# A change to a kernel

A Trainium2 kernel in raw Bass. Each change is traced through the code before it is run; then its result is given, and at the end why.

## The inputs

From the reference program:

~~~python
D_MODEL = 1024
BATCH = 1
SEQ = 256
DEPTH = 2
HEAD_DIM = 64
SB_HEADS = (3 * D_MODEL) // (8 * HEAD_DIM)
FOX_HEADS = (3 * D_MODEL) // (8 * HEAD_DIM)
SB_DIM = SB_HEADS * HEAD_DIM
FOX_DIM = FOX_HEADS * HEAD_DIM
POOL_WINDOWS = (2, 4, 8, 16)
POOL_DIM = D_MODEL // 4
POOL_GROUP = POOL_DIM // len(POOL_WINDOWS)
MIX_DIM = SB_DIM + FOX_DIM + POOL_DIM
SPLIT_POINTS = [SB_DIM, 2 * SB_DIM, 3 * SB_DIM,
                3 * SB_DIM + FOX_DIM, 3 * SB_DIM + 2 * FOX_DIM, 3 * SB_DIM + 3 * FOX_DIM,
                3 * SB_DIM + 3 * FOX_DIM + FOX_HEADS]
C_IN = 3 * SB_DIM + 3 * FOX_DIM + FOX_HEADS + POOL_DIM
Q_BLOCK = 128
MEM_LEN = 256
XA_HEADS = 4
XA_HEAD_DIM = D_MODEL // XA_HEADS
D_FF = ((8 * D_MODEL // 3 + 255) // 256) * 256
N_EXPERTS = 8
TOP_K = 2
MOE_BLOCK = 256
N_DENSE = (DEPTH + 1) // 2
N_MOE = DEPTH // 2
EPS = 1e-6
kernel_name = 'hymba_sb_fox_pool_moe_trunk'
_drawn_inputs = setup_inputs
def setup_inputs(seed: int = 0) -> dict:
    key = jax.random.key(seed)
    ks = jax.random.split(key, 26)
    f32 = jnp.float32
    def nrm(k, shape, fan_in):
        return jax.random.normal(k, shape, f32) * (fan_in ** -0.5)
    def gain(k, shape):
        return 1.0 + 0.05 * jax.random.normal(k, shape, f32)
    return {
        'x': jax.random.normal(ks[0], (BATCH, SEQ, D_MODEL), f32),
        'mem': jax.random.normal(ks[1], (BATCH, MEM_LEN, D_MODEL), f32),
        'mix_norm_pre': gain(ks[2], (DEPTH, D_MODEL)),
        'mix_norm_post': gain(ks[3], (DEPTH, D_MODEL)),
        'w_in': nrm(ks[4], (DEPTH, D_MODEL, C_IN), D_MODEL),
        'b_forget': 2.0 + 0.5 * jax.random.normal(ks[5], (DEPTH, FOX_HEADS), f32),
        'pool_w': nrm(ks[6], (DEPTH, len(POOL_WINDOWS), POOL_GROUP, POOL_GROUP), POOL_GROUP),
        'pool_scale': 1.0 + 0.1 * jax.random.normal(ks[7], (DEPTH, POOL_DIM), f32),
        'w_out': nrm(ks[8], (DEPTH, MIX_DIM, D_MODEL), MIX_DIM),
        'xa_norm_pre': gain(ks[9], (DEPTH, D_MODEL)),
        'xa_norm_post': gain(ks[10], (DEPTH, D_MODEL)),
        'mem_norm': gain(ks[11], (DEPTH, D_MODEL)),
        'xa_wq': nrm(ks[12], (DEPTH, D_MODEL, D_MODEL), D_MODEL),
        'xa_wkv': nrm(ks[13], (DEPTH, D_MODEL, 2 * D_MODEL), D_MODEL),
        'xa_wo': nrm(ks[14], (DEPTH, D_MODEL, D_MODEL), D_MODEL),
        'ffn_norm_pre': gain(ks[15], (DEPTH, D_MODEL)),
        'ffn_norm_post': gain(ks[16], (DEPTH, D_MODEL)),
        'dense_w_gate': nrm(ks[17], (N_DENSE, D_MODEL, D_FF), D_MODEL),
        'dense_w_up': nrm(ks[18], (N_DENSE, D_MODEL, D_FF), D_MODEL),
        'dense_w_down': nrm(ks[19], (N_DENSE, D_FF, D_MODEL), D_FF),
        'router_w': nrm(ks[20], (N_MOE, D_MODEL, N_EXPERTS), D_MODEL),
        'moe_w_gate': nrm(ks[21], (N_MOE, N_EXPERTS, D_MODEL, D_FF), D_MODEL),
        'moe_w_up': nrm(ks[22], (N_MOE, N_EXPERTS, D_MODEL, D_FF), D_MODEL),
        'moe_w_down': nrm(ks[23], (N_MOE, N_EXPERTS, D_FF, D_MODEL), D_FF),
    }
def setup_inputs(seed=0):
    import zlib
    import numpy as np
    out = dict(_drawn_inputs(seed))
    spreads = {}
    factors = {}
    for name, (base, spread) in spreads.items():
        noise = np.random.default_rng([zlib.crc32(name.encode()), seed]).standard_normal(out[name].shape)
        drawn = base * np.exp(spread * noise) if base else spread * noise
        out[name] = __import__('jax').numpy.asarray(drawn.astype(out[name].dtype))
    for name, factor in factors.items():
        out[name] = (out[name] * factor).astype(out[name].dtype)
    return out
~~~

## The kernel

This version passes the check below. Parts that the changes do not touch are left out, as marked.

~~~python
from contextlib import ExitStack, nullcontext
import numpy as np
import concourse.bass as bass
from concourse import mybir
ALU = mybir.AluOpType
ACT = mybir.ActivationFunctionType
AX_X = mybir.AxisListType.X
F32 = mybir.dt.float32
F32R = mybir.dt.float32r
I32 = mybir.dt.int32
U32 = mybir.dt.uint32
P = 128
D = 1024
SEQ = 256
DEPTH = 2
KT = D // P
# ... lines 17 to 31 left out
HALF = 512
BANKS = 8
# ... lines 34 to 45 left out
HALVES = 4
HALF_PIECE = PIECE // 2
WIDE = 2 * FFC
WIDE_STEPS = 6
GROUPS = 4
UNITS = ((1, 0, 6), (0, 0, 3), (3, 0, 6), (0, 3, 6), (2, 0, 6), (6, 0, 6), (5, 0, 3), (4, 0, 6), (5, 3, 6), (7, 0, 6))
COUNT_UNITS = len(UNITS)
# ... lines 53 to 91 left out
C_MOE = (DEPTH - 1) * (PIECES + MIXER) + PIECES
TOTAL = C_MOE + MIXER * EXPERTS
def of_step(s):
    return 2 if s < WIDE_STEPS - 1 else 1
def in_stream():
    order = []
    for u, (_, start, stop) in enumerate(UNITS):
# ... lines 99 to 105 left out
STREAM = in_stream()
PLACE_OF = {what: C_MOE + n for n, what in enumerate(STREAM)}
PIECES_BEFORE = [sum(what[0] < u for what in STREAM) for u in range(COUNT_UNITS + 1)]
assert len(STREAM) == MIXER * EXPERTS
def piece(u, kind, s, i=0):
    return PLACE_OF[u, kind, s, i]
# ... lines 112 to 115 left out
def rows_at(u, s, where):
    _, start, stop = UNITS[u]
# ... lines 118 to 134 left out
        at = slice(n * FFC, (n + 1) * FFC)
# ... lines 136 to 172 left out
def build(nc, a, out, consts_dram):
    with ExitStack() as ctx:
        def sb(name, shape, dt=F32):
            return ctx.enter_context(nc.sbuf_tensor(name, shape, dt))
        def sem(name):
            return ctx.enter_context(nc.semaphore(name))
        banks = ctx.enter_context(nc.psum_tensor("banks", [P, BANKS, HALF], F32))
# ... lines 180 to 216 left out
        with ExitStack() as as_parts:
            share_parts = as_parts.enter_context(nc.sbuf_tensor("share_parts", [P, 4096], F32R))
        after_heads = sb("after_heads", [P, 4096])
        with ExitStack() as as_low:
            rows_low = as_low.enter_context(nc.sbuf_tensor("rows_low", [P, 2, KT, SEQ], F32R))
        token_rows = sb("token_rows", [P, 2, KT, SEQ])
        rows_high = sb("rows_high", [P, KT, P], F32R)
        piece_high = sb("piece_high", [P, HALVES, HALF_PIECE], F32R)
# ... lines 225 to 271 left out
        y_high = view(share_parts, 0, 2, D)
# ... lines 273 to 315 left out
        gate_slot = view(small, 204, 2)
# ... lines 317 to 348 left out
        fox_scored, fox_masked, fox_exp, fox_prob, fox_turned, fox_pt, fox_out, fox_high, fox_mix = (
            sem(f"fox_{n}") for n in ("scored", "masked", "exp", "prob", "turned", "pt", "out", "high", "mix"))
        sb_scored, sb_soft, sb_kept, sb_summed, sb_logw, sb_wt, sb_out, sb_high, sb_mix = (
            sem(f"sb_{n}") for n in ("scored", "soft", "kept", "summed", "logw", "wt", "out", "high", "mix"))
        xa_scored, xa_max, xa_exp, xa_prob, xa_turned, xa_pt, xa_out, xa_high, xa_mix = (
            sem(f"xa_{n}") for n in ("scored", "max", "exp", "prob", "turned", "pt", "out", "high", "mix"))
# ... lines 355 to 365 left out
        rest_done, half_done = sem("rest_done"), sem("half_done")
        half_high, half_low = sem("half_high"), sem("half_low")
        rows_high_ready, rows_low_ready = sem("rows_high_ready"), sem("rows_low_ready")
# ... lines 369 to 374 stand in the diff
        chosen_ready = sem("chosen_ready")
        rank_full, rank_ready = sem("rank_full"), sem("rank_ready")
        place_ready, place_rows_ready = sem("place_ready"), sem("place_rows_ready")
        gathered, x_ready = sem("gathered"), sem("x_ready")
        spread_full, spread_ready = sem("spread_full"), sem("spread_ready")
        sum_full, sum_added = sem("sum_full"), sem("sum_added")
# ... lines 381 to 385 left out
        def wait_moved(eng, n):
            for who, moved in enumerate((tile_act, tile_dve)):
# ... lines 388 to 390 left out
        def highs_before(n):
            names = [None] + DEPTH * [name for name, _ in ORDER]
# ... lines 393 to 415 left out
        def split_tile(layer, stage, i):
            src = banks[:, tile(layer, stage, i) % BANKS, :]
            if stage == "pool":
                g, d = G_POOL + 2 * layer + i, 2 * PAIRS + i
                return [(mix_high[:, d, :], src[:, 0:SEQ], gcols[:, g:g + 1], mix_low[:, d, :])]
            parts = []
            for j in range(2):
                d = 2 * i + j
                g = GAIN_OF[stage] + KT * layer + d
                high, low = (mix_high, mix_low) if stage == "xaT" else (x_high, x_low)
                parts.append((high[:, d, :], src[:, j * SEQ:(j + 1) * SEQ], gcols[:, g:g + 1], low[:, d, :]))
            return parts
        def plain_tile(move, layer, stage, i):
            src = banks[:, tile(layer, stage, i) % BANKS, 0:SEQ]
            cols = slice(i // 2 * FFC, (i // 2 + 1) * FFC)
            if stage == "f":
                return move(forget[0:HEADS, 0, :], src[0:HEADS, :])
            if stage == "u":
                return move(u_pad[:, i, PAD:], src)
            if stage == "fqk":
                for h in (2 * (i % PAIRS), 2 * (i % PAIRS) + 1):
                    ins = move((fox_q if i < PAIRS else fox_k)[own_rows(h), h, :], src[own_rows(h), :],
                               HD ** -0.5 if i < PAIRS else 1.0)
                return ins
            if stage == "sqk":
                return move(qkT[:, 2 * PAIRS + i, :], src, HD ** -0.5 if i < PAIRS else 1.0)
            if stage == "xk":
                return move(xkT[:, i, :], src)
            if stage == "xq":
                return move(xqT[:, i, :], src, XHD ** -0.5)
# ... lines 446 to 449 left out
            return move(dst[:, i % 2, cols], src)
        c_moe = C_MOE
        def width(s):
            return of_step(s) * FFC
        def blocks_per_step(s):
            return width(s) // P
        def wait_mixed(eng, c):
            eng.wait_ge(mixed, MIXER + (c - c_moe + 1))
# ... lines 458 to 463 left out
        def turned_of(s):
            return view(banks[:, 7, :], 0, GROUPS, P)[:, 0:2 * of_step(s), :]
        def turned_wide(s):
            both = banks[:, 4:6, :].rearrange("p a b -> p (a b)")
            return view(both, 0, GROUPS, SEQ)[:, 0:2 * of_step(s), :]
        def halves_at(e, s):
            at = 2 if is_last(e, s) else 0
            return range(at, at + of_step(s))
        def columns_at(e, s):
            return slice(P, 2 * P) if is_last(e, s) else slice(0, P)
        def rows_bank(groups):
            return 7 if groups < GROUPS else 6
        def count_of(eng, e):
            return eng.value_load(count_i[0:1, UNITS[e][0]:UNITS[e][0] + 1], min_val=0, max_val=SEQ)
        def experts(eng, name, do):
            for e in range(COUNT_UNITS):
# ... lines 480 to 486 left out
                else:
                    eng.br_cond(tokens < MOST[here - 1] + 1, f"{name}_under{here}_{e}", f"{name}_at{here}_{e}")
                    with nc.body(f"{name}_at{here}_{e}", valid_engines=[eng.engine]):
                        eng.br_cond(tokens < MOST[here] + 1, f"{name}_class{here}_{e}", f"{name}_over{here}_{e}")
                with nc.body(f"{name}_class{here}_{e}", valid_engines=[eng.engine]):
# ... lines 492 to 494 left out
        def other_classes(eng, name, do):
            for e in range(COUNT_UNITS):
                tokens, here, before = counts[name][e], STRAIGHT.get(e, 1), chosen_in[name][e]
                def choose(label, classes):
                    with nc.body(f"{name}_{label}_{e}", parent=before, valid_engines=[eng.engine]):
                        if len(classes) == 1:
                            eng.br(f"{name}_class{classes[0]}_{e}")
                            return
                        rest = "_".join(str(groups) for groups in classes[1:])
                        eng.br_cond(tokens < MOST[classes[0]] + 1, f"{name}_class{classes[0]}_{e}", f"{name}_of{rest}_{e}")
                    choose(f"of{rest}", classes[1:])
                if here > 0:
                    choose(f"under{here}", list(range(0, here)))
                choose(f"over{here}", list(range(here + 1, GROUPS + 1)))
                for groups in range(0, GROUPS + 1):
                    if groups != here:
                        with nc.body(f"{name}_class{groups}_{e}", parent=before, valid_engines=[eng.engine]):
# ... lines 512 to 517 left out
        def decay_rows(h, at):
            first_row = HD - HD * (h % 2) + at
            return slice(first_row, first_row + HEADS)
        def head_bank(layer, b):
# ... lines 522 to 534 stand in the diff
            if groups == 3:
                return banks[:, 6, 3 * P + block:3 * P + block + 1]
            return banks[:, 7, SEQ + block:SEQ + block + 1]
        more_from = c_moe + RAW
# ... lines 539 to 549 left out
        def half_number(c, half):
            return 2 * (c - c_moe) + half
        def halves(e, kind, s):
            return [(piece(e, kind, s, i), half) for i in range(of_step(s)) for half in range(2)]
# ... lines 554 to 561 stand in the diff
            return raw_at(c)[:, half * HALF_PIECE:(half + 1) * HALF_PIECE]
        h_last = view(raw_at(TOTAL), 0, TT, D)
        gpost_last = raw_at(TOTAL + 1)[:, 0:D]
# ... lines 565 to 573 left out
        def _(sp):
# ... lines 575 to 590 left out
            def load(c, r=0, n=None):
# ... lines 592 to 599 left out
                elif RAW <= c < more_from:
                    sp.wait_ge(low_ready, r * RAW + (c - RAW + 1))
                src = a["pieces"][bass.ds(n + c, 1), :, :].rearrange("o p n -> p (o n)") if n is not None else a["pieces"][c]
                sp.dma_start(raw_at(c), src).then_inc(raw_in[slot(c)], 16)
# ... lines 604 to 635 left out
        def _(pool):
# ... lines 637 to 652 left out
            for layer in range(DEPTH):
# ... lines 654 to 666 left out
                for c in range(2):
                    u = u_pad[:, c, :]
                    end = PAD + SEQ
                    def wider(dst, src, shift):
                        lo = 2 * shift - 1
                        chain(pool.tensor_tensor(dst[:, lo:end], src[:, lo:end], src[:, lo - shift:end - shift], ALU.add))
# ... lines 673 to 677 left out
                    for half, src in enumerate((run_a, run_b)):
                        rows = slice(64 * half, 64 * half + 64)
                        chain(pool.tensor_tensor(pool_r[rows, c, :], src[rows, PAD:end], inv_count[rows, c, :], ALU.mult))
# ... lines 681 to 694 left out
            def places_of_rows(e):
                n = UNITS[e][0]
                pool.wait_ge(spread_full, e)
                for t in range(TT):
# ... lines 699 to 702 left out
                    for i, again in enumerate(rank_again):
# ... lines 704 to 719 left out
        def _(act):
# ... lines 721 to 725 left out
            def move(out_, in_, scale=1.0):
                return act.activation(out_, in_, ACT.Copy, scale=scale)
# ... lines 728 to 761 left out
            def take(layer, stage, i):
                n = tile(layer, stage, i)
                if splits(layer, stage):
                    act.wait_ge(tile_full, n + 1)
                    for dst, src, gain, _ in split_tile(layer, stage, i):
                        ins = move(dst, src, gain)
                    ins.then_inc(tile_high, 1)
                elif stage in NORMED:
                    act.wait_ge(tile_full, n + 1)
                    rms_part(norm(layer, 2 * NORMED.index(stage) + 1), i % 2, i // 2, 4, banks[:, n % BANKS, 0:FFC])
                elif MOVER[n] == 0:
# ... lines 773 to 801 left out
            def head_front(layer, i):
# ... lines 803 to 809 left out
                for t, cols in enumerate((slice(0, P), slice(P, TRI))):
# ... lines 811 to 898 left out
            def expert(e, groups):
                blocks, bank = blocks_of(groups), rows_bank(groups)
                def take_silu(s):
                    wait_mixed(act, piece(e, "gate", s, of_step(s) - 1))
# ... lines 903 to 905 left out
                    elif groups == 1:
                        ins = act.activation(inner[s % 2][:, 0:width(s) // 2], banks[:, 4, 0:width(s) // 2], ACT.Silu)
                    elif groups < GROUPS:
# ... lines 909 to 912 left out
                def take_spread(at):
                    act.wait_ge(spread_full, e + 1)
                    for block in range(blocks):
                        move(gate_slot[:, block:block + 1], gate_column(groups, block))
                    move(spread[:, 0:blocks, :].rearrange("p a b -> p (a b)"),
                         banks[:, at, 0:blocks * SEQ]).then_inc(spread_ready, 1)
                start, stop = UNITS[e][1:]
                last = stop - 1
                def next_rows(s, where):
                    what = rows_at(e, s, where)
                    if what == "spread":
                        take_spread(5 if groups == 3 and where == "mid" else bank)
                    elif what is not None:
                        take_rows(e + 1, what, bank)
# ... lines 927 to 941 stand in the diff
                        else:
                            act.wait_ge(half_done, c - 2 - c_moe + 1)
                    if half == 0:
# ... lines 945 to 949 left out
                def take_last_turned():
                    act.wait_ge(hidden_turned, step_at(e, last) + 1)
                    if of_step(last) == 2:
                        move(turned_parts[:, 0, 0:2, :], turned_of(last)[:, 0:2, :]).then_inc(first_high, 1)
                    else:
                        move(turned_parts[:, 0, 0:2, :], turned_of(last)).then_inc(turned_high, 1)
                        act.nop().then_inc(first_high, 1)
                def take_rest_turned():
                    act.wait_ge(first_turned, e + 1)
                    wait_mixed(act, piece(e, "down", last - 1, 1))
                    move(turned_parts[:, 0, 2:4, :], turned_of(last)[:, 2:4, :]).then_inc(turned_high, 1)
                def split_expert():
# ... lines 962 to 969 left out
                    for s in range(start, stop):
                        ups = halves(e, "up", s)
                        downs = halves(e, "down", s - 1) if s > start else []
# ... lines 973 to 987 left out
                        next_rows(s, "out")
                    take_last_turned()
                    next_rows(last, "mid")
# ... lines 991 to 996 stand in the diff
                        make_high(c, half)
                    take_output()
                if groups == 3:
                    return split_expert()
                act.nop().then_inc(rest_silu, stop - start)
                act.nop().then_inc(turned_high, stop - start)
                act.nop().then_inc(half_high, 2 * (PIECES_BEFORE[e + 1] - PIECES_BEFORE[e]))
                act.nop().then_inc(rows_high_ready, 1)
                act.nop().then_inc(first_high, 1)
                for s in range(start, stop):
# ... lines 1007 to 1012 stand in the diff
            for layer in range(DEPTH):
                pre(layer, 0)
                if layer == 0:
                    split(0, 0)
                    act.wait_ge(vectors_in, 16)
                    act.nop().then_inc(tile_act, 1)
# ... lines 1019 to 1095 left out
        def _(dve):
# ... lines 1097 to 1104 left out
            def normed(n, t, dst, src):
                return dve.tensor_scalar(dst[:, t, :], src[:, t, :], inv_rms(n, t), None, ALU.mult)
# ... lines 1107 to 1109 left out
            def give_gain(dst, src, at, post=gpost):
                return dve.tensor_tensor(dst, src, post[:, at], ALU.mult)
# ... lines 1112 to 1114 left out
            def move(out_, in_, scale=1.0):
                return dve.tensor_scalar(out_, in_, scale, None, ALU.mult)
            def low(out_, in_, high, gain=None):
                if gain is None:
                    return dve.tensor_tensor(out_, in_, plain(high), ALU.subtract)
                return dve.scalar_tensor_tensor(out=out_, in0=in_, scalar=gain, in1=plain(high), op0=ALU.mult,
                                                op1=ALU.subtract)
            def split(layer, c, r=0):
                dve.wait_ge(high_ready, r * RAW + (c + 1))
                low(low_at(c), raw_at(c), high_at(c)).then_inc(low_ready, 1)
            def take(layer, stage, i):
                n = tile(layer, stage, i)
                if splits(layer, stage):
                    dve.wait_ge(tile_high, highs_before(n) + 1)
                    for high, src, gain, dst in split_tile(layer, stage, i):
                        ins = low(dst, src, high, gain)
                    ins.then_inc(tile_dve, 1)
                elif stage in NORMED:
# ... lines 1133 to 1140 left out
                elif MOVER[n] == 1:
# ... lines 1142 to 1173 left out
            def head_front(layer, i):
# ... lines 1175 to 1178 left out
                for t, cols in enumerate((slice(0, P), slice(P, TRI))):
# ... lines 1180 to 1190 left out
                for t, cols in enumerate((slice(0, P), slice(P, TRI))):
# ... lines 1192 to 1194 left out
            def heads(layer):
                for i in range(1, HEADS + 2):
# ... lines 1197 to 1205 left out
                    if i >= 2 and i % 2 == 1:
                        pair = (i - 3) // 2
                        dve.wait_ge(sb_high, PAIRS * layer + pair + 1)
                        low(mix_low[:, pair, :], head_bank(layer, 7)[:, 0:SEQ], mix_high[:, pair, :]).then_inc(sb_mix, 1)
                        dve.wait_ge(fox_high, PAIRS * layer + pair + 1)
                        low(mix_low[:, PAIRS + pair, :], head_bank(layer, 6)[:, 0:SEQ],
# ... lines 1212 to 1225 left out
            def xa_heads(layer):
                for i in range(2, XH + 2):
# ... lines 1228 to 1232 left out
                    low(mix_low[:, both, :].rearrange("p a b -> p (a b)"), cross_bank(layer, 4 + j % 2),
# ... lines 1234 to 1241 left out
            def take_hidden(n, last=False):
                dve.wait_ge(hT_half, n + 1)
                high, dst = hT_last if last else (hT_high, hT_low)
                low(dst, hidden, high).then_inc(hT_ready, 1)
# ... lines 1246 to 1261 left out
            def take_output(layer, c):
                dve.wait_ge(gpost_in, 16 * (3 * layer + 3))
                before = parts_before(layer, "y")
                for t in range(TT):
# ... lines 1266 to 1269 left out
                    for hh in (1, 0):
                        at = slice(hh * HALF, (hh + 1) * HALF)
# ... lines 1272 to 1289 left out
            def add_share(e, i):
                t, hh = i // 2, i % 2
                dve.wait_ge(sum_full, e * 4 + (i + 1))
                dst = res[:, t, hh * HALF:(hh + 1) * HALF]
# ... lines 1294 to 1297 left out
            def expert(e, groups):
                blocks = blocks_of(groups)
                def multiply(s):
                    dve.wait_ge(silu_ready, step_at(e, s) + 1)
                    wait_mixed(dve, piece(e, "up", s, of_step(s) - 1))
# ... lines 1303 to 1305 left out
                    elif groups == 1:
                        some, up = inner[s % 2][:, 0:width(s) // 2], banks[:, 5, 0:width(s) // 2]
                    elif groups < GROUPS:
# ... lines 1309 to 1312 left out
                def take_turned(s):
# ... lines 1314 to 1317 left out
                    elif groups == 1:
                        parts = halves_at(e, s)
                        ins = move(turned[:, parts[0]:parts[-1] + 1, 0:P], turned_of(s)[:, 0:len(parts), :])
                    elif groups == 2:
                        ins = move(turned[:, 0:2 * of_step(s), columns_at(e, s)], turned_of(s))
                    elif groups == 3:
                        dve.wait_ge(turned_high, step_of(e, s) + 1)
                        some = slice(0, blocks_per_step(s))
                        ins = low(turned_parts[:, 1, some, :], turned_of(s), turned_parts[:, 0, some, :])
                    else:
                        ins = move(turned[:, 0:2 * of_step(s), :], turned_wide(s))
                    ins.then_inc(hT_ready, 1)
# ... lines 1330 to 1338 stand in the diff
                            add_share(e - 1, i)
                def take_last_turned():
                    if of_step(last) == 2:
                        dve.wait_ge(first_high, e + 1)
                        low(turned_parts[:, 1, 0:2, :], turned_of(last)[:, 0:2, :],
                            turned_parts[:, 0, 0:2, :]).then_inc(first_turned, 1)
                    else:
                        take_turned(last)
                        dve.nop().then_inc(first_turned, 1)
                def take_rest_turned():
                    dve.wait_ge(turned_high, step_of(e, last) + 1)
                    low(turned_parts[:, 1, 2:4, :], turned_of(last)[:, 2:4, :], turned_parts[:, 0, 2:4, :]).then_inc(hT_ready, 1)
                def multiply_rest(s):
                    dve.wait_ge(rest_silu, step_of(e, s) + 1)
                    used = slice(0, QUARTER * blocks_per_step(s))
                    rest = inner_rest[s % 2][used, :]
                    dve.tensor_tensor(rest, rest, banks[used, 6, P:2 * P], ALU.mult).then_inc(rest_hidden, 1)
# ... lines 1356 to 1359 left out
                def make_low(c, half):
                    dve.wait_ge(half_high, half_number(c, half) + 1)
                    if half == 0:
                        dve.wait_ge(rest_done, c - c_moe + 1)
                    low(low_half(c, half), raw_half(c, half), high_half(c, half)).then_inc(half_low, 1)
                def split_expert():
                    dve.wait_ge(rows_high_ready, e + 1)
                    low(rows_low[:, e % 2, :, 0:P], token_rows[:, e % 2, :, 0:P], rows_high[:, :, :]).then_inc(rows_low_ready, 1)
                    for c, half in halves(e, "gate", start):
                        make_low(c, half)
                    for s in range(start, stop):
                        ups = halves(e, "up", s)
                        downs = halves(e, "down", s - 1) if s > start else []
# ... lines 1373 to 1377 left out
                        else:
                            add_shares((0, 1))
# ... lines 1380 to 1386 left out
                        else:
                            add_shares((2, 3))
                        if s < last:
                            for c, half in halves(e, "gate", s + 1):
                                make_low(c, half)
                    take_last_turned()
# ... lines 1393 to 1398 stand in the diff
                        make_low(c, half)
                    take_output()
                if groups == 3:
                    return split_expert()
                dve.nop().then_inc(rest_hidden, stop - start)
                dve.nop().then_inc(rest_ready, stop - start)
                dve.nop().then_inc(half_low, 2 * (PIECES_BEFORE[e + 1] - PIECES_BEFORE[e]))
                dve.nop().then_inc(rows_low_ready, 1)
                dve.nop().then_inc(first_turned, 1)
# ... lines 1408 to 1422 stand in the diff
                                         op0=ALU.mult, op1=ALU.mult).then_inc(row_gained, 1)
            def low_rows(pair):
                at = slice(pair * SEQ, (pair + 1) * SEQ)
                dve.wait_ge(row_high, TT)
                low(xn_low[:, :, at], xn[:, :, at], xn_high[:, :, at]).then_inc(row_low, 1)
            def route():
# ... lines 1429 to 1452 left out
                low_rows(0)
# ... lines 1454 to 1457 left out
                for pair in range(1, ROW_PAIRS):
                    low_rows(pair)
# ... lines 1460 to 1489 left out
            for layer in range(DEPTH):
# ... lines 1491 to 1498 left out
                low(f_low, w_forget[:, layer, :, :], f_high).then_inc(forget_low, 1)
# ... lines 1500 to 1568 left out
        def _(pe):
# ... lines 1570 to 1736 left out
            def down(c, at, n, begin=False, halves=False):
# ... lines 1738 to 1740 left out
                for b in range(TT):
                    for hh in range(2):
                        for j in range(FPS):
                            ins = product(banks[:, 2 * b + hh, :],
                                          parts(hT_last if halves else (hT_high, hT_low), every, j, slice(b * P, (b + 1) * P)),
                                          parts(wt, every, j, slice(hh * HALF, (hh + 1) * HALF)),
# ... lines 1747 to 1750 left out
            def step(c, at, n, begin=False):
                gate_or_up(c, at, 0, before=n)
                gate_or_up(c + 1, (at + 1) % SPLIT, 1, before=n)
                down(c + 2, (at + 2) % SPLIT, n - 1, begin)
            def gather(e, pair, bank):
                pe.wait_ge(place_ready, TT * (e + 1))
                for d in (2 * pair, 2 * pair + 1):
                    for h, part in enumerate((xn_high, xn_low)):
                        for t in range(TT):
                            ins = pe.matmul(banks[:, bank, d % 2 * SEQ:(d % 2 + 1) * SEQ], part[:, t, d * P:(d + 1) * P],
                                            place[:, t, :], start=(h == 0 and t == 0), stop=(h == 1 and t == TT - 1),
                                            skip_group_check=True)
                ins.then_inc(gathered, 1)
# ... lines 1764 to 1769 stand in the diff
                        for m in range(blocks):
                            for n, part in enumerate((y_high, y_low(e))):
                                ins = pe.matmul(banks[:, i, :], spread[:, m, t * P:(t + 1) * P],
                                                part[:, m, hh * HALF:(hh + 1) * HALF], start=(m == 0 and n == 0),
                                                stop=(m == blocks - 1 and n == 1))
                        ins.then_inc(sum_full, 1)
                with pe.If(counts["pe"][e] < P + 1):
                    add(1)
                with pe.Else():
                    add(2)
            def expert(e, groups):
                blocks, bank = blocks_of(groups), rows_bank(groups)
# ... lines 1782 to 1785 left out
                def wait_first_rows(i):
                    pe.wait_ge(x_ready, i + 1)
                    pe.wait_ge(x_by_dve, i + 1)
                    if i:
                        pe.nop().then_inc(x_ready, len(FIRST_BY_DVE))
                def plain_product(dst, stay, move, start, stop):
                    return pe.matmul(dst, stay, move, start=start, stop=stop, skip_group_check=True)
                def columns(half, s):
                    kind, dst = ("gate", "up")[half], banks[:, 4 + half, :]
                    per, w = KT // of_step(s), width(s)
                    for i in range(of_step(s)):
                        c = piece(e, kind, s, i)
# ... lines 1798 to 1801 left out
                        for k in range(per):
                            first, last = i == 0 and k == 0, i == of_step(s) - 1 and k == per - 1
# ... lines 1804 to 1807 left out
                            elif groups == 1:
# ... lines 1809 to 1812 left out
                            elif groups == 2:
                                ins = plain_product(dst[:, 0:w], x[:, i * per + k, 0:P], wt[:, k, :], first, last)
                            else:
                                for b in range(blocks):
# ... lines 1817 to 1819 left out
                def rest_columns(half, s):
                    kind, per = ("gate", "up")[half], KT // of_step(s)
                    for i in range(of_step(s)):
                        c = piece(e, kind, s, i)
# ... lines 1824 to 1827 left out
                        for k in range(per):
                            for q in range(blocks_per_step(s)):
                                ins = plain_product(banks[q * QUARTER:(q + 1) * QUARTER, 6, half * P:(half + 1) * P],
                                                    x[:, i * per + k, P:P + QUARTER], wt[:, k, q * P:(q + 1) * P],
                                                    i == 0 and k == 0, i == of_step(s) - 1 and k == per - 1)
                        ins.then_inc(rest_done, 1)
                def count_half(ins, half):
                    ins.then_inc(mixed if half else half_done, 1)
                def split_columns(which, s):
                    kind, dst = ("gate", "up")[which], banks[:, 4 + which, 0:width(s)]
                    per = KT // of_step(s) // 2
                    at = 0
                    for c, half in halves(e, kind, s):
                        pe.wait_ge(half_low, half_number(c, half) + 1)
                        w_h, w_l = (view(t, 0, per, width(s)) for t in (high_half(c, half), low_half(c, half)))
                        for k in range(per):
                            ins = product(dst, (rows_high[:, at, :], rows_low[:, e % 2, at, 0:P]), (w_h[:, k, :], w_l[:, k, :]),
# ... lines 1845 to 1847 left out
                def split_outputs(s, of=None, ready=True):
# ... lines 1849 to 1852 left out
                    for i in range(of_step(s)) if of is None else of:
                        c = piece(e, "down", s, i)
                        for j in range(FPS):
                            pe.wait_ge(half_low, half_number(c, j) + 1)
                            w_h, w_l = high_half(c, j), low_half(c, j)
                            for hh in range(2):
                                half = slice(hh * HALF, (hh + 1) * HALF)
# ... lines 1860 to 1862 left out
                def turn(s):
                    pe.wait_ge(hidden_ready, step_at(e, s) + 1)
                    if groups == GROUPS:
                        for b in range(blocks):
# ... lines 1867 to 1869 left out
                    else:
                        for j in range((1, of_step(s))[groups] if groups < 2 else blocks_per_step(s)):
# ... lines 1872 to 1876 left out
                def outputs(s, of=None):
# ... lines 1878 to 1880 left out
                    for i in range(of_step(s)) if of is None else of:
                        c = piece(e, "down", s, i)
# ... lines 1883 to 1885 left out
                        for hh in range(2):
                            half = slice(hh * HALF, (hh + 1) * HALF)
                            if groups == 1:
                                for j in range(FPS):
                                    own = slice(j * HALF_BLOCK, (j + 1) * HALF_BLOCK)
                                    at = halves_at(e, s)
                                    if of_step(s) == 2:
# ... lines 1893 to 1896 left out
                            elif groups == 2:
# ... lines 1898 to 1900 left out
                            else:
                                for b in range(blocks):
# ... lines 1903 to 1906 left out
                def quarter_outputs(s, of=range(2)):
# ... lines 1908 to 1910 left out
                    for hh in of:
                        for q in range(blocks_per_step(s)):
                            if hh == 0 and q % 2 == 0:
                                wait_loaded(pe, piece(e, "down", s, q // 2))
                            own = slice(q * QUARTER, (q + 1) * QUARTER)
                            wt = view(raw_at(piece(e, "down", s, q // 2)), 0, FPS, D)
                            ins = plain_product(banks[own, hh, :], turned[:, halves_at(e, s)[0], own],
                                                wt[:, q % 2, hh * HALF:(hh + 1) * HALF], s == start, True)
                            if hh and q % 2:
                                ins.then_inc(mixed, 1)
                def rest_outputs(s):
# ... lines 1922 to 1924 left out
                    for i in range(of_step(s)):
                        wait_loaded(pe, piece(e, "down", s, i))
                    for hh in range(2):
                        for q in range(blocks_per_step(s)):
                            own = slice(q * QUARTER, (q + 1) * QUARTER)
                            wt = view(raw_at(piece(e, "down", s, q // 2)), 0, FPS, D)
                            ins = plain_product(banks[own, 2 + hh, :], turned_rest[:, own],
                                                wt[:, q % 2, hh * HALF:(hh + 1) * HALF], s == start, True)
                            if hh and q % 2:
                                ins.then_inc(rest_done, 1)
                def scatter(at_bank):
                    n = UNITS[e][0]
                    pe.wait_ge(place_rows_ready, TT * (e + 1))
                    for m in range(blocks):
# ... lines 1939 to 1948 left out
                    for m in range(blocks):
# ... lines 1950 to 1958 left out
                def wait_rows_taken():
                    what, rows_pending[0] = rows_pending[0], None
                    if what == "spread":
                        pe.wait_ge(spread_ready, e + 1)
                    elif what is not None:
# ... lines 1964 to 1974 left out
                def serial_expert():
                    for s in range(start, stop):
# ... lines 1977 to 1980 left out
                        if e and s == start:
                            share(e - 1, range(4))
# ... lines 1983 to 1992 left out
                def split_expert():
                    for s in range(start, stop):
# ... lines 1995 to 1997 left out
                            pe.wait_ge(rest_ready, step_of(e, s))
                        rest_columns(0, s)
                        rest_columns(1, s)
# ... lines 2001 to 2018 stand in the diff
                            wait_rows_taken()
                            turn(s)
                            next_rows(s, "mid")
                            rest_outputs(s)
                            split_outputs(s - 1, range(1, 2))
                        elif s > start:
                            split_outputs(s - 1)
                            next_rows(s, "out")
                    if of_step(last) == 2:
# ... lines 2028 to 2038 left out
                pe.nop().then_inc(rest_turned, stop - start)
                pe.nop().then_inc(rest_done, PIECES_BEFORE[e + 1] - PIECES_BEFORE[e])
                pe.nop().then_inc(half_done, PIECES_BEFORE[e + 1] - PIECES_BEFORE[e])
                if groups == GROUPS:
                    return serial_expert()
                which = quarter_outputs if groups == 0 else outputs
                for s in range(start, stop):
                    if s == start + (stop - start) // 2:
# ... lines 2047 to 2060 stand in the diff
                    if s == last:
                        which(s - 1, range(1))
                        next_rows(s, "mid")
# ... lines 2064 to 2066 left out
                    elif s > start:
# ... lines 2068 to 2072 left out
            pe.nop().then_inc(tile_full, 1)
            keep_busy(banks[:, 0, :], AT_START)
            for layer in range(DEPTH):
# ... lines 2076 to 2118 left out
                if layer == 0:
# ... lines 2120 to 2124 left out
                    down(c + MIXER - 1, 2, STEPS - 1, halves=True)
                    pe.nop().then_inc(hidden_turned, STEPS)
# ... lines 2127 to 2132 left out
                for n, k in enumerate((0, 1, 4, 5, 2, 3, 6, 7)):
# ... lines 2134 to 2161 left out
                share(COUNT_UNITS - 1, range(4))
# ... lines 2163 to 2182 left out
~~~

## The check

Each version is built for the chip and then run in the instruction-level simulator with its race detector on. The run must end, and the outputs must be finite and agree with the reference within bounds. A version can fail by a data race, a semaphore race, a deadlock, NaN or inf, wrong values, a read of memory that it has not written, or a refusal by the build. The simulator fills memory that was never written with NaN and refuses most reads of bytes that still belong to an earlier tile.

## Change 1, to the kernel above

~~~diff
--- before.py
+++ after.py
@@ -369,6 +369,7 @@
         turned_high = sem("turned_high")
         first_high, first_turned = sem("first_high"), sem("first_turned")
         y_high_ready, y_low_ready = sem("y_high_ready"), sem("y_low_ready")
+        rest_high_ready, rest_low_ready = sem("rest_high_ready"), sem("rest_low_ready")
         logits_full, logits_moved, logits_back = sem("logits_full"), sem("logits_moved"), sem("logits_back")
         router_widened = sem("router_widened")
         gap_ready, gap_exp = sem("gap_ready"), sem("gap_exp")
@@ -522,13 +523,14 @@
             return banks[:, (tile(layer, "pool") + b) % BANKS, :]
         def cross_bank(layer, b):
             return banks[:, (tile(layer, "xq") + b) % BANKS, :]
-        def output_parts(e, blocks):
-            low_rows = y_low(e)
-            if blocks == 1:
-                return [(y_high[:, 0, j * HALF:(j + 1) * HALF], low_rows[:, 0, j * HALF:(j + 1) * HALF], banks[:, j, :],
-                         gate_slot[:, 0:1]) for j in range(2)]
-            return [(y_high[:, j, :], low_rows[:, j, :], banks[:, 2 * j:2 * j + 2, :].rearrange("p a b -> p (a b)"),
-                     gate_slot[:, j:j + 1]) for j in range(2)]
+        def output_block(e, j):
+            return (y_high[:, j, :], y_low(e)[:, j, :], banks[:, 2 * j:2 * j + 2, :].rearrange("p a b -> p (a b)"),
+                    gate_slot[:, j:j + 1])
+        def output_parts(e, groups):
+            if groups == GROUPS:
+                return [output_block(e, j) for j in range(2)]
+            return [(y_high[:, 0, j * HALF:(j + 1) * HALF], y_low(e)[:, 0, j * HALF:(j + 1) * HALF], banks[:, j, :],
+                     gate_slot[:, 0:1]) for j in range(2)]
         def gate_column(groups, block):
             if groups == GROUPS:
                 return banks[:, 7, block:block + 1]
@@ -554,8 +556,7 @@
         def high_half(c, half):
             return piece_high[:, half_number(c, half) % HALVES, :]
         def y_low(e):
-            at = 2 * ((PIECES_BEFORE[e + 1] + 1) % 2)
-            return piece_high[:, at:at + 2, :]
+            return rows_low[:, e % 2, :, :].rearrange("p k s -> p (k s)").rearrange("p (b d) -> p b d", b=2)
         def low_half(c, half):
             return raw_low_at(c)[:, half * HALF_PIECE:(half + 1) * HALF_PIECE]
         def raw_half(c, half):
@@ -927,15 +928,18 @@
                 def take_output():
                     act.wait_ge(spread_ready, e + 1)
                     wait_mixed(act, piece(e, "down", last, of_step(last) - 1))
-                    for high, _, src, of_slot in output_parts(e, blocks):
+                    for high, _, src, of_slot in output_parts(e, groups):
                         move(high, src, of_slot).then_inc(y_high_ready, 1)
+                def take_rest_output():
+                    act.wait_ge(spread_ready, e + 1)
+                    act.wait_ge(rest_done, piece(e, "down", last, of_step(last) - 1) - c_moe + 1)
+                    high, _, src, of_slot = output_block(e, 1)
+                    move(high, src, of_slot).then_inc(rest_high_ready, 1)
                 def take_rest(s):
                     act.wait_ge(rest_done, piece(e, "up", s, of_step(s) - 1) - c_moe + 1)
                     used = slice(0, QUARTER * blocks_per_step(s))
                     act.activation(inner_rest[s % 2][used, :], banks[used, 6, 0:P], ACT.Silu).then_inc(rest_silu, 1)
                 def make_high(c, half):
-                    if e and c - c_moe == PIECES_BEFORE[e] + 1 and half == 0:
-                        act.wait_ge(sum_full, 4 * e)
                     if c - c_moe >= PIECES_BEFORE[e] + 2:
                         if half:
                             wait_mixed(act, c - 2)
@@ -991,6 +995,7 @@
                     downs = halves(e, "down", last)
                     for c, half in downs[:2]:
                         make_high(c, half)
+                    take_rest_output()
                     if of_step(last) == 2:
                         take_rest_turned()
                     for c, half in downs[2:]:
@@ -1007,6 +1012,8 @@
                     take_silu(s)
                     for where in ("up", "out", "mid"):
                         next_rows(s, where)
+                wait_mixed(act, piece(e, "down", last, of_step(last) - 1))
+                act.nop().then_inc(rest_high_ready, 1)
                 take_output()
             act.preload_act_table_set("natural_log_exp_and_others")
             act.dma_start(gcols[:, :], a["gains"]).then_inc(vectors_in, 16)
@@ -1330,9 +1337,13 @@
                 start, stop = UNITS[e][1:]
                 last = stop - 1
                 def take_output():
-                    for j, (high, rest, src, of_slot) in enumerate(output_parts(e, blocks)):
+                    for j, (high, rest, src, of_slot) in enumerate(output_parts(e, groups)):
                         dve.wait_ge(y_high_ready, 2 * e + j + 1)
                         low(rest, src, high, of_slot).then_inc(y_low_ready, 1)
+                def take_rest_output():
+                    dve.wait_ge(rest_high_ready, e + 1)
+                    high, rest, src, of_slot = output_block(e, 1)
+                    low(rest, src, high, of_slot).then_inc(rest_low_ready, 1)
                 def add_shares(which):
                     if e:
                         for i in which:
@@ -1393,6 +1404,7 @@
                     downs = halves(e, "down", last)
                     for c, half in downs[:2]:
                         make_low(c, half)
+                    take_rest_output()
                     if of_step(last) == 2:
                         take_rest_turned()
                     for c, half in downs[2:]:
@@ -1408,15 +1420,17 @@
                 for s in range(start, stop):
                     if s > start and groups < GROUPS:
                         take_turned(s - 1)
-                    if s == start:
+                    if s == start and groups:
                         add_shares((0, 1))
                     multiply(s)
                     if s == start:
-                        add_shares((2, 3))
+                        add_shares((2, 3) if groups else range(4))
                     if groups == GROUPS:
                         take_turned(s)
                 if groups < GROUPS:
                     take_turned(last)
+                dve.wait_ge(rest_high_ready, e + 1)
+                dve.nop().then_inc(rest_low_ready, 1)
                 take_output()
             def make_row(t):
                 dve.scalar_tensor_tensor(out=xn[:, t, :], in0=h_res[:, t, :], scalar=inv_rms(norm(DEPTH - 1, 4), t), in1=gpre,
@@ -1764,6 +1778,7 @@
             def share(e, halves):
                 pe.wait_ge(spread_ready, e + 1)
                 pe.wait_ge(y_low_ready, 2 * (e + 1))
+                pe.wait_ge(rest_low_ready, e + 1)
                 def add(blocks):
                     for i in halves:
                         t, hh = i // 2, i % 2
@@ -2001,18 +2016,20 @@
                         if s > start:
                             rest_outputs(s - 1)
                         else:
-                            if e:
-                                share(e - 1, range(4))
                             pe.wait_ge(rows_low_ready, e + 1)
                         pe.wait_ge(silu_ready, step_at(e, s))
                         split_columns(0, s)
                         if s > start:
                             wait_rows_taken()
                             turn(s - 1)
+                        elif e:
+                            share(e - 1, (0, 1))
                         turn_rest(s)
                         split_columns(1, s)
                         if s > start:
                             pe.wait_ge(hT_ready, step_at(e, s - 1) + 1)
+                        elif e:
+                            share(e - 1, (2, 3))
                         next_rows(s, "up")
                         if s == last:
                             split_outputs(s - 1, range(1))
@@ -2047,14 +2064,14 @@
                         ahead = pe.mark_branch_hint_location()
                     pe.wait_ge(silu_ready, step_at(e, s))
                     columns(0, s)
-                    if e and s == start:
+                    if e and s == start and groups:
                         share(e - 1, (0, 1))
                     if s > start:
                         wait_rows_taken()
                         turn(s - 1)
                     columns(1, s)
                     if e and s == start:
-                        share(e - 1, (2, 3))
+                        share(e - 1, (2, 3) if groups else range(4))
                     if s > start:
                         pe.wait_ge(hT_ready, step_at(e, s - 1) + 1)
                     next_rows(s, "up")
~~~

### Trace

1. The diff, in order.
 - New semaphores `rest_high_ready`, `rest_low_ready`.
 - `output_parts` now takes `groups`: two whole blocks only for `GROUPS`, otherwise two 512-column halves of block 0. `output_block(e, 1)` covers banks 2 and 3.
 - `y_low(e)` moves from `piece_high` to `rows_low[:, e % 2]`.
 - ACT: `take_rest_output` is added for class 3, the `sum_full` wait in `make_high` is removed, and other classes get a `wait_mixed` and a nop.
 - DVE: matching `take_rest_output`, a wait and nop for other classes; class 0 does its four shares after `multiply`.
 - PE: `share` waits on `rest_low_ready`; the split path's shares move behind `split_columns(0)` and `split_columns(1)`; class 0 shares once, after `columns(1)`.

2. Shape of the new `y_low`. One plane of `rows_low` is KT*SEQ = 8*256 = 2048 elements, and the rearrange gives [P, 2, 1024]. This equals `y_high`'s shape. The dtype stays F32R as in `piece_high`, so the matmul operand and DVE output types are unchanged. No allocation grows.

3. What else lives there? `as_low` closes before `token_rows` is allocated, with the same [P, 2, KT, SEQ] and 4-byte elements, so the two appear to share bytes. `low(rows_low[:, e % 2, :, 0:P], token_rows[:, e % 2, :, 0:P], ...)` is then an in-place update. So `y_low(e)` covers unit e's own gathered rows: block 0 covers k = 0..3, block 1 covers k = 4..7, all 256 columns.

4. Does class 3 overwrite rows still being read? Block 1 is written first, by DVE after `rest_high_ready >= e + 1`. ACT gives that after `rest_done >= piece(e, "down", last, ...) - c_moe + 1`, which `rest_outputs(last)` supplies. In PE order for `s == last`: `rest_columns`, `split_columns(0, s)`, `split_columns(1, s)`, then `turn(s)` and `rest_outputs(s)`. The Trainium skill's TensorE page says matmuls start and complete in program order, so the reads of `rows_low` and of `x[..., P:P + QUARTER]` are over. The remaining `split_outputs` read pieces and turned parts only. Block 0 comes after `wait_mixed` on the last down piece. Closed. For the other classes, both writes follow `wait_mixed` of the last down piece, behind every `columns`.

5. Can unit e+1 overwrite `y_low(e)` before `share(e)`? During unit e+1, ACT's `take_rows(e + 2, ...)` writes plane (e+2) % 2 = e % 2, the same plane. Trip e=0: `y_low(0)` in plane 0; unit 1 gathers unit 2's rows into plane 0. The PE gather is issued by `next_rows`, whose first printed call in a step is `next_rows(s, "up")`. In the split path `share(e - 1, (2, 3))` stands directly before it; in the ordinary path `share(e - 1, (2, 3) if groups else range(4))` does as well; the serial path has `share(e - 1, range(4))` at `s == start`, with its following lines left out. The gather increments `gathered` after the share's matmuls, which ACT's row taking depends on (wait line left out). For unit 9 no further rows follow, and the final `share(COUNT_UNITS - 1, range(4))` reads plane 1.

6. Removed `sum_full` wait. It stopped `make_high` in e from overwriting `y_low(e-1)` in `piece_high`. Does another reader of those slots need it? For the first two pieces of e, the earlier readers are unit e-1's `split_outputs` and `make_low`. ACT's own `take_output` of e-1 waited `wait_mixed` of the final down piece, whose matmuls needed `half_low`. All readers are finished, so the removal leaves nothing open.

7. Banks 2 and 3. `share(e)` writes `banks[:, 0..3]`. Could it overwrite rest outputs still being read by DVE? The wait `rest_low_ready >= e + 1` follows DVE's `low`, which follows ACT's `move`. While ACT and then DVE read banks 2 and 3, PE writes banks 0 and 1 in `split_outputs`. ACT and DVE are ordered by `rest_high_ready`. No bank conflict appears.

8. `y_high[:, 1, :]` is written earlier than before. Its last reader is `share(e - 1)`, issued in unit e's first step, ahead of the final `rest_outputs` on PE; ACT waits for that. `gate_slot` for e is moved in `take_spread`, which the preceding `next_rows(last, "mid")` can reach at the latest; `spread_ready >= e + 1` is also waited for. Closed.

9. Counts. `y_high_ready` and `y_low_ready` rise by 2 per unit in every class, since `output_parts` returns two entries either way. The new pair rises by 1 per unit: class 3 by the real operations, others by nops. Could a nop overtake an earlier unit's engine increment? ACT's nop stands behind `wait_mixed` of unit e's end, which PE reaches after `share(e-1)` waited `rest_low_ready >= e`; that covers unit e-1's `rest_high_ready` too. DVE's nop waits `rest_high_ready >= e + 1`, behind the same chain. Increments are ordered.

10. Deadlock at the end of class 3. ACT: `downs[:2]`, then the wait on `rest_done`. PE's `rest_outputs(last)` stands after `split_outputs(s - 1, range(1))` and `turn(last)`, which need the previous step's downs and first turned data, not `downs[2:]`. DVE already needed the same `rest_done` value of a down piece for `make_low` of `downs[:2]`. ACT's following `take_rest_turned` waits `first_turned`, given by DVE's `take_last_turned` before its new wait. No cycle. For a unit with `stop` = 6, `last` = 5, `of_step` = 1: `downs` has two halves, `blocks_per_step` = 2, one `rest_done` increment, matching one piece.

11. Deadlock at the start of class 3. `split_columns(0)` needs gate lows, made before DVE's loop; `share (0, 1)` precedes `turn_rest`; `share (2, 3)` follows `split_columns(1)`, which needs the up lows. DVE's `add_shares((0, 1))` and `add_shares((2, 3))` have lines 1380 to 1386 between them, left out. A stall would need up lows behind the second pair; no printed line shows that. Class 0: DVE does `multiply(start)`, then four shares; PE does `columns(1)`, then four shares. Orders match.

12. Data read by `share`: `add(1)` takes block 0, `add(2)` both. Counts above P are class 3 or `GROUPS`, judging from the rest columns at P onward, and both fill block 1.

13. Forecast: no fault stands. The riskiest new access is `y_low(e)` laid over unit e's token rows, closed by the PE order of `share` before `next_rows(s, "up")` and by the `rest_done` and `wait_mixed` waits. The residual risk is the order of DVE's hidden lines and the serial path's hidden lines.

Verdict before the run: it passes the check (chance of passing: 82 in 100).

### Result

The version passed the check. It also gave the right result on a Trainium2 chip.

## Why change 1 passed

A near version failed with a semaphore race:

~~~text
SemaphoreRace: Activation (I-2491) increments semaphore 206:rest_high_ready from 4 to 5 and is not ordered after DVE (I-6791)'s wait for it >= 4, which can be met by Activation (I-2469) (incremented it to 4) and also by this update: on hardware the wait may pass after either.
~~~

From that version to this one:

~~~diff
--- before.py
+++ after.py
@@ -1009,9 +1009,10 @@
                 act.nop().then_inc(rows_high_ready, 1)
                 act.nop().then_inc(first_high, 1)
-                act.nop().then_inc(rest_high_ready, 1)
                 for s in range(start, stop):
                     take_silu(s)
                     for where in ("up", "out", "mid"):
                         next_rows(s, where)
+                wait_mixed(act, piece(e, "down", last, of_step(last) - 1))
+                act.nop().then_inc(rest_high_ready, 1)
                 take_output()
             act.preload_act_table_set("natural_log_exp_and_others")
@@ -1417,5 +1418,4 @@
                 dve.nop().then_inc(rows_low_ready, 1)
                 dve.nop().then_inc(first_turned, 1)
-                dve.nop().then_inc(rest_low_ready, 1)
                 for s in range(start, stop):
                     if s > start and groups < GROUPS:
@@ -1430,4 +1430,6 @@
                 if groups < GROUPS:
                     take_turned(last)
+                dve.wait_ge(rest_high_ready, e + 1)
+                dve.nop().then_inc(rest_low_ready, 1)
                 take_output()
             def make_row(t):
~~~

The place most open to breakage was the pair of counters stepped once per unit, where a unit outside class 3 steps them with a nop. In the near version ACT's nop stood at the head of the unit. The message shows it: ACT's I-2491 takes `rest_high_ready` from 4 to 5, unordered after DVE's wait for 4. That wait is `take_rest_output` of unit 3, a class 3 run, since the near version has no other DVE wait on this semaphore. I-2491 is unit 4's nop, since a class 3 increment would stand behind `share(3, ...)`. Unit 3 is `(0, 3, 6)`: `of_step(last)` is 1, `downs[2:]` is empty, and no printed wait makes ACT follow DVE's wait before it enters unit 4.

Now the nop follows `wait_mixed(act, piece(e, "down", last, of_step(last) - 1))`. PE gets there only after `share(e - 1, ...)` passed `pe.wait_ge(rest_low_ready, e + 1)` with the earlier unit's number, 4 here, and DVE gives that 4 after its own wait. On DVE, `dve.wait_ge(rest_high_ready, e + 1)` before its nop likewise keeps `rest_low_ready` from stepping before PE's `share` wait; a version with only that half left early is not shown. The rule: an increment that can also meet a `wait_ge` for the value before it must be ordered after that wait, or after the increments that this wait counted.

The trace in hindsight. Step 9 decided it: it asked whether a nop could overtake and closed the question with `wait_mixed`, `share(e-1)` and `rest_low_ready >= e`, the very chain that the near version lacked. Step 10 has one false phrase: "the same `rest_done` value" for DVE's `make_low` of `downs[:2]`. That holds where `of_step(last)` is 1; for the units with `stop` 3 it is 2, and ACT's new wait uses the second down piece's number, still met by the same `rest_outputs(last)`. Steps 5, 7 and 11 rest partly on left-out lines, and step 12 on a guess about the classes. The pass settles the open order of DVE's shares for the simulated counts.

To carry over. When a per-unit semaphore is stepped by a real operation in one branch and by a nop in the others, check that each nop is ordered after the previous unit's wait on that semaphore, or after the increments that this wait counted, not merely that the counts add up.
